# A change to a kernel

A Trainium2 kernel in raw Bass. Each change is traced through the code before it is run; then its result is given, and at the end why.

## The inputs

From the reference program:

~~~python
D_MODEL = 1024
BATCH = 1
SEQ = 512
DEPTH = 1
RET_HEADS = 4
RET_DK = 128
RET_DV = 256
RET_CHUNK = 128
ROPE_BASE = 10000.0
ATT_PATTERNS = ((128, 1), (512, 4), (2048, 16))
ATT_GROUPS = 3
ATT_HEADS_PER_GROUP = 4
ATT_HEADS = ATT_GROUPS * ATT_HEADS_PER_GROUP
ATT_DH = 128
ATT_QBLOCK = 128
REL_BUCKETS = 32
REL_MAX_EXACT = REL_BUCKETS // 2
REL_MAX_DIST = 2048
N_EXPERTS = 32
TOP_K = 4
D_EXPERT = D_MODEL
SWIGLU_LIMIT = 7.0
SWIGLU_ALPHA = 1.702
MOE_BLOCK = 128
EPS = 1e-6
GN_EPS = 1e-5
RET_QK_W = RET_HEADS * RET_DK
RET_V_W = RET_HEADS * RET_DV
ATT_W = ATT_HEADS * ATT_DH
ATT_OUT_W = ATT_HEADS_PER_GROUP * ATT_DH
IN_SPLITS = (RET_QK_W, RET_QK_W, RET_V_W, RET_V_W, ATT_W, ATT_W, ATT_W, D_MODEL, D_MODEL)
IN_W = 9728
MIX_WIDTH = D_MODEL
DA_HEADS = 4
DA_QK_DIM = 64
DA_V_DIM = 2 * DA_QK_DIM
DA_WIDTH = DA_HEADS * DA_V_DIM
GLA_HEADS = 4
GLA_V_DIM = 64
GLA_K_DIM = GLA_V_DIM // 2
GLA_WIDTH = GLA_HEADS * GLA_V_DIM
GLA_GATE_RANK = 16
GLA_GATE_NORM = 16.0
def setup_inputs(seed=0):
    out = dict(first_inputs(seed))
    for name, value in second_inputs(seed + 1).items():
        if name != "x":
            out[name + "_2"] = value
    for name, value in third_inputs(seed + 2).items():
        if name != "x":
            out[name + "_3"] = value
    return out
def setup_inputs(seed=0):
    import zlib
    import numpy as np
    out = dict(_drawn_inputs(seed))
    spreads = {}
    factors = {'b_mlp1': 5.074,
     'b_mlp2': 5.02,
     'rwkv_k_k_3': 6.966,
     'rwkv_ln_w_3': 8.0,
     'rwkv_ln_b_3': 8.0,
     'norm_final_3': 2.692}
    for name, (base, spread) in spreads.items():
        noise = np.random.default_rng([zlib.crc32(name.encode()), seed]).standard_normal(out[name].shape)
        drawn = base * np.exp(spread * noise) if base else spread * noise
        out[name] = jnp.asarray(drawn.astype(out[name].dtype))
    for name, factor in factors.items():
        out[name] = (out[name] * factor).astype(out[name].dtype)
    return out
~~~

## The kernel

This version passes the check below. Parts that the changes do not touch are left out, as marked.

~~~python
import math
from contextlib import ExitStack
from dataclasses import dataclass
from typing import Callable
import numpy as np
import concourse.bass as bass
from concourse import mybir
F32 = mybir.dt.float32
F32R = mybir.dt.float32r
I32 = mybir.dt.int32
ALU = mybir.AluOpType
ACT = mybir.ActivationFunctionType
AX = mybir.AxisListType.X
P = 128
D = 1024
S = 512
NT = S // P
# ... lines 18 to 23 left out
EXPERTS = 32
# ... lines 25 to 54 left out
class Kit:
# ... lines 56 to 60 left out
        self.ident = self.sb(ctx, "identity", [P, P])
        self.ones = self.sb(ctx, "ones", [P, P])
        self.ps = ctx.enter_context(nc.psum_tensor("psum", [P, 8, 512], F32))
# ... lines 64 to 75 left out
        self.loads, self.loads_n = self.sem("loads"), 0
# ... lines 77 to 81 left out
    def sb(self, ctx, name, shape, dt=F32):
        return ctx.enter_context(self.nc.sbuf_tensor(name, shape, dt))
    def gap(self, ctx, name, nbytes, side="left"):
        ctx.enter_context(self.nc.sbuf_tensor(f"{name}_gap", [P, nbytes // 4], F32, side=side))
# ... lines 86 to 146 left out
def linear(K, stage, kind, src, per_unit, act=None, dve=None, act_runs_ahead=2):
# ... lines 148 to 212 left out
class SplitAhead:
    def __init__(self, K, n):
        self.K, self.nc = K, K.nc
# ... lines 216 to 238 left out
    def make_low(self, po, n, place):
        raw, high, low = self.views(n, place)
        po.wait_ge(self.K.rounded, self.number(n, place))
        self.nc.gpsimd.tensor_tensor(low, raw, high.bitcast(F32), ALU.subtract).then_inc(self.K.split, 1)
# ... lines 243 to 261 left out
        K, nc = self.K, self.nc
# ... lines 263 to 281 left out
class SourceAhead(SplitAhead):
# ... lines 283 to 297 left out
    def low(self, ve, i):
        ve.wait_ge(self.a_high, i + 1)
        part = self.part_of(i)
        self.nc.vector.tensor_tensor(part[:, 1, :, :], self.src[:, 2 * i:2 * i + 2, :], part[:, 0, :, :].bitcast(F32),
                                     ALU.subtract).then_inc(self.a_split, 1)
    def products(self, pe):
        K, n, x = self.K, self.first, self.part_of(0)
# ... lines 305 to 313 left out
class SplitWeights(SplitAhead):
    def __init__(self, K, stage, last=None):
# ... lines 316 to 340 left out
    def used(self, ins, place):
# ... lines 342 to 386 left out
def linear_split(K, stage, kind, src, per_unit, act=None, dve=None, act_runs_ahead=2, paired=True, tiles=None,
                 after=None, guests=(), lead=None, parts=None, hold=False, loads=None, onward=None,
                 source=None):
# ... lines 390 to 548 left out
        def scalar(sc, follow=None):
# ... lines 550 to 561 left out
        def vector(ve, follow=None):
# ... lines 563 to 602 left out
class Columns:
    def __init__(self, K, name, vectors, ctx, cols=None):
        self.K, self.vectors, self.at, r = K, vectors, {}, 0
# ... lines 606 to 617 left out
    def pe(self, pe, bank):
        K, r = self.K, self.n
        pe.wait_ge(self.loaded, 16 * len(self.vectors))
        K.nc.tensor.transpose(K.ps[:, bank, 0:r], self.raw[0:r, :], K.ident[0:r, 0:r]).then_inc(self.turned, 1)
# ... lines 622 to 624 left out
class Norm:
    def __init__(self, K, name, ctx, scale, shift, dst=None, pair=None, xn=None, junk=None):
        self.K, self.nc, self.scale, self.shift, self.dst, self.pair = K, K.nc, scale, shift, dst, pair
        self.name, n_ = name, lambda s: K.sem(f"{name}_{s}")
# ... lines 629 to 648 left out
    def act_tiles(self, sc):
# ... lines 650 to 655 left out
        def root(t):
            sc.wait_ge(self.var, t + 1)
            nc.scalar.activation(self.sd[:, t:t + 1], ss[:, 0, t:t + 1], ACT.Sqrt, scale=1.0 / D).then_inc(self.root, 1)
        def scale(t):
# ... lines 660 to 777 left out
class Modulation:
    def __init__(self, K, stage, ctx, c_cols, bias_cols, bias, gates, mods, gains, vector, sections, chunk, part_banks,
                 total_banks):
        self.K, self.nc, self.c, self.bias_cols, self.bias = K, K.nc, c_cols, bias_cols, bias
        self.gates, self.mods, self.gains, self.sections, self.chunk = gates, mods, gains, sections, chunk
        self.part_banks, self.total_banks = part_banks, total_banks
        n_ = lambda s: K.sem(f"{stage}_{s}")
# ... lines 785 to 802 left out
    def act_begin(self, sc):
        self.nc.scalar.activation(self.cv, self.c, ACT.Sigmoid).then_inc(self.sig_done, 1)
    def dve_constants(self, ve):
        K, nc = self.K, self.nc
# ... lines 807 to 819 left out
        K, ahead = self.K, len(self.part_banks)
# ... lines 821 to 842 left out
    def dve_section(self, ve, i):
        K, nc, out, s = self.K, self.nc, self.total(i), self.sections[i]
        sec, half = s // 2, s % 2
        ve.wait_ge(self.summed, i + 1)
        if sec in (2, 5):
            ve.wait_ge(self.loaded, 16 * self.gate_loads)
            gate = self.gates[:, sec // 3, half * 512:(half + 1) * 512]
            nc.vector.tensor_tensor(gate, gate, out, ALU.add).then_inc(self.evac, 1)
            return
        nc.vector.tensor_tensor(self.diag[:, :, :], out.rearrange("p (k q) -> p k q", q=P),
                                K.ident[:, :].unsqueeze(1).to_broadcast([P, 4, P]), ALU.mult).then_inc(self.evac, 1)
# ... lines 854 to 927 left out
        self.K, self.nc, self.gain = K, K.nc, gain
        n_ = lambda s: K.sem(f"{name}_{s}")
# ... lines 930 to 972 left out
def leave_and_enter(K, C, key, C3, dst, pair, xg, tile, bias, lam, M):
    nc = K.nc
    n_ = lambda s: K.sem(f"turnover_{s}")
    first, scaled, second, summed, root, inverted = (
        n_(s) for s in ("first", "scaled", "second", "summed", "root", "inverted"))
    with ExitStack() as ctx:
# ... lines 979 to 983 left out
        with nc.Block() as block:
# ... lines 985 to 995 left out
            def _(sc):
# ... lines 997 to 1010 left out
                nc.scalar.activation(sd[:, :, :], sums[:, :, :], ACT.Sqrt, scale=1.0 / D).then_inc(root, 1)
# ... lines 1012 to 1058 left out
def add_residual(K, stage, src, per_unit, gate=None, norm=None, final=None, guests=(), lead=None, parts=None, loads=None,
                 onward=None, source=None):
    nc = K.nc
    tiles, after = K.sem(f"{stage}_tiles"), norm or final
# ... lines 1063 to 1118 left out
def retention(K, pair, retpair, spare, name, rel, hot, jobs):
# ... lines 1120 to 1126 left out
    with ExitStack() as ctx:
# ... lines 1128 to 1142 left out
        ps = K.ps
        with nc.Block() as block:
# ... lines 1145 to 1205 left out
            def _(sc):
# ... lines 1207 to 1211 left out
                for h in range(RH):
# ... lines 1213 to 1232 left out
                    nc.scalar.activation(sg[:, :, :].rearrange("p t n -> p (t n)"),
                                         ps[:, 6:8, :].rearrange("p t n -> p (t n)"), ACT.Sigmoid).then_inc(g_done, 1)
# ... lines 1235 to 1242 left out
            def _(ve):
                def low_output(h):
                    ve.wait_ge(out_done, h + 1)
                    nc.vector.tensor_tensor(retpair[:, 1, 2 * h:2 * h + 2, :], ps[:, 2:4, :],
                                            retpair[:, 0, 2 * h:2 * h + 2, :].bitcast(F32), ALU.subtract).then_inc(low_done, 1)
# ... lines 1248 to 1294 left out
class BiasTables:
    def __init__(self, K, name, ctx, rel, hot_dram, jobs, heads, bank, room):
        self.K, self.nc, self.rel, self.hot_dram, self.jobs, self.heads = K, K.nc, rel, hot_dram, jobs, heads
        n_ = lambda s: K.sem(f"{name}_{s}")
# ... lines 1299 to 1301 left out
        self.rows = K.nc.dram_tensor(f"{name}_rows", (heads, self.width), F32, kind="Internal").ap()
# ... lines 1303 to 1338 left out
        self.K, self.nc, n_ = K, K.nc, lambda s: K.sem(f"b2_lam_{s}")
# ... lines 1340 to 1354 left out
        K, nc, gq, lv = self.K, self.nc, self.gq, self.lv
# ... lines 1356 to 1364 left out
        K, nc = self.K, self.nc
# ... lines 1366 to 1368 left out
def dilated(K, pair, attT, T0, T12, M):
# ... lines 1370 to 1375 left out
    scale = float(P) ** -0.5
    ps = K.ps
    with ExitStack() as ctx:
# ... lines 1379 to 1388 left out
        with nc.Block() as block:
# ... lines 1390 to 1394 left out
            def _(pe):
# ... lines 1396 to 1404 left out
                def turn_output(u):
# ... lines 1406 to 1408 left out
                    nc.tensor.transpose(ps[:, 7, 0:P], o[:, :], K.ident[:, :]).then_inc(o_turned, 1)
# ... lines 1410 to 1467 left out
            def _(sc):
# ... lines 1469 to 1475 left out
                for h in range(AH):
# ... lines 1477 to 1497 left out
                    for c in range(4):
                        u = 4 * h + c
                        sc.wait_ge(maxed, u + 1)
                        nc.scalar.activation(s[:, u % 2, :], s[:, u % 2, :], ACT.Exp, bias=nm[:, u % 2:u % 2 + 1],
                                             scale=1.0, accum_out=l[:, u % 2:u % 2 + 1]).then_inc(softmax, 1)
# ... lines 1503 to 1518 left out
            def _(ve):
                def soften(u):
# ... lines 1521 to 1524 left out
                    nc.vector.scalar_tensor_tensor(s[:, u % 2, 0:S], ps[:, b, :], scale, T0[:, h, 3 - c:3 - c + S],
                                                   ALU.mult, ALU.add).then_inc(biased, 1)
                    nc.vector.scalar_tensor_tensor(s[:, u % 2, S:], ps[:, b + 1, 0:2 * P], scale, T12[:, h, :],
# ... lines 1528 to 1554 left out
class RouteTables:
    def __init__(self, K, ctx, leave, A, gates):
        right = lambda name, shape, dt=F32: ctx.enter_context(K.nc.sbuf_tensor(f"rt_{name}", shape, dt, side="right"))
        self.K, self.A, self.gates = K, A, gates
# ... lines 1559 to 1565 stand in the diff
        self.b1_high, self.b2_gated, self.b2_high = (K.sem(f"rt_{s}") for s in ("b1_high", "b2_gated", "b2_high"))
    def sp(self, sp):
        K, A = self.K, self.A
        K.load(sp, self.w[:, :, :], A["w_router"][0].rearrange("(k p) e -> p k e", p=P))
# ... lines 1570 to 1575 left out
        K.load(sp, self.slots[:, :], A["k_slots"])
# ... lines 1577 to 1580 left out
    def b1_part(self, i):
        return self.b1[:, :].rearrange("p (a n) -> p a n", n=512)[:, :, 256 * i:256 * i + 256]
    def act_step(self, sc, j, i):
        nc, raw = self.K.nc, self.b1_raw
        if (j, i) == (1, 2):
            sc.wait_ge(self.K.loads, self.K.loads_n)
            nc.scalar.activation(self.b1_part(0), raw[:, :, 0:256], ACT.Copy).then_inc(self.b1_high, 1)
            nc.scalar.activation(self.b1_part(1), raw[:, :, 256:512], ACT.Identity, scale=1.0,
                                 bias=self.K.ones[:, 0:1]).then_inc(self.b1_high, 1)
# ... lines 1590 to 1592 left out
    def dve_step(self, ve, j, i):
        K, nc, raw, slots = self.K, self.K.nc, self.b1_raw, self.slots
        if (j, i) == (1, 2):
            ve.wait_ge(K.loads, K.loads_n)
# ... lines 1597 to 1604 stand in the diff
                                    ALU.subtract)
            nc.vector.scalar_tensor_tensor(self.b1_part(1)[32:64], raw[32:64, :, 256:512], 1.0,
# ... lines 1607 to 1612 stand in the diff
    nc = K.nc
    A = K.A
    logit_done, masked, placed = K.sem("rt_logits"), K.sem("rt_masked"), K.sem("rt_placed")
# ... lines 1616 to 1620 left out
    posm, gate, gsplit, h_rows = mix.posm, mix.gate, mix.gsplit, mix.rows[0]
    X, B, gT, listing = mix.X, mix.B, mix.gT, mix.listing
# ... lines 1623 to 1625 left out
    with ExitStack() as ctx:
# ... lines 1627 to 1631 left out
        mask, before = K.sb(ctx, "rt_mask", [P, NT + 2, E]), K.sb(ctx, "rt_before", [P, NT + 1, E])
# ... lines 1633 to 1644 left out
        with nc.Block() as block:
# ... lines 1646 to 1653 left out
            def _(pe):
# ... lines 1655 to 1675 left out
                nc.tensor.matmul(counts, K.ones[:, :], before[:, :, :], start=False, stop=True).then_inc(placed, 1)
# ... lines 1677 to 1689 left out
                nc.tensor.matmul(listing, K.ones[:, :], spread[:, :, :], start=True, stop=True).then_inc(listed, 1)
# ... lines 1691 to 1697 left out
            def _(sc):
# ... lines 1699 to 1703 left out
                for t in range(NT):
                    if t == 2:
                        X.act_first_high(sc, 3)
                        sc.wait_ge(masked, 1)
                        nc.scalar.activation(gate[:, :, :], lg[:, :, :], ACT.Exp).then_inc(exp_out, 1)
# ... lines 1709 to 1716 left out
            def _(ve):
# ... lines 1718 to 1730 left out
                nc.vector.tensor_copy(B["ps_row"], R.slots[:, 5:6]).then_inc(X.esel, 1)
# ... lines 1732 to 1750 left out
                nc.vector.tensor_tensor(lg[:, :, :], lg[:, :, :], m8[:, :, 0:1].to_broadcast([P, NT, E]),
                                        ALU.subtract).then_inc(masked, 1)
# ... lines 1753 to 1760 left out
                K.dve_link(nc.vector.tensor_tensor(gsplit[:, :, 1, :], g, gsplit[:, :, 0, :].bitcast(F32), ALU.subtract))
                nc.vector.tensor_copy(B["gcol"][:, :, 2:4], gsplit[:, :, 0:2, 0:1].rearrange("p t s a -> p t (s a)").bitcast(F32))\
# ... lines 1763 to 1768 left out
                K.dve_link(nc.vector.tensor_scalar(posm[:, :, :], posm[:, :, :], 1.0, None, ALU.subtract))
                nc.vector.tensor_tensor(B["gcol"][:, :, 0:1], posm[:, :, 0:1], R.from_end[:, :].unsqueeze(2), ALU.subtract)
                nc.vector.tensor_tensor(B["pick"][:, :, :], posm[:, :, 0:1].to_broadcast([P, NT, CAP]),
# ... lines 1772 to 1776 left out
                nc.vector.tensor_tensor_scan(rank[:, :], K.ones[:, 0:E * spans], held[:, :], -1.0, ALU.mult, ALU.add)\
# ... lines 1778 to 1786 left out
                nc.vector.tensor_tensor(spread[:, :, :], K.ident[:, 0:SPILLS].unsqueeze(1).to_broadcast([P, 2, SPILLS]),
# ... lines 1788 to 1794 left out
                K.dve_link(nc.vector.tensor_copy(unit_e[:, :], unit_f[:, :]))
                K.dve_link(nc.vector.tensor_scalar(unit_last[:, :], rank[:, E * spans - 1:], float(EXPERTS), None,
                                                   ALU.add))
HALVES = 6
# ... lines 1799 to 1805 stand in the diff
        n_ = lambda s: K.sem(f"moe_{s}")
        self.used, self.high, self.low = n_("used"), n_("high"), n_("low")
        self.picked, self.placed, self.read, self.staged = n_("picked"), n_("placed"), n_("read"), n_("staged")
# ... lines 1809 to 1815 stand in the diff
        self.landed = [n_(f"landed{i}") for i in range(RING)]
        self.y_stored, self.gathering, self.scattering = n_("y_stored"), n_("gathering"), n_("scattering")
        self.first = K.stream.span["moe"][0]
    def ring_slot(self, chunk):
# ... lines 1820 to 1825 left out
    def act_high(self, sc, u, j):
        chunk = j // 2
        sc.wait_ge(self.landed[self.ring_slot(chunk)], u * 32 + 16 * (chunk // RING + 1))
        sc.wait_ge(self.used, u * PER + (j - HALVES + 1))
# ... lines 1830 to 1833 left out
    def dve_low(self, ve, u, j):
        ve.wait_ge(self.high, u * PER + (j + 2))
        flat = lambda a: a.rearrange("p a n -> p (a n)")
        high = flat(self.B["high"][:, j % HALVES:j % HALVES + 2, :]).bitcast(F32)
        self.nc.vector.tensor_tensor(flat(self.low_of(j, 2)), self.K.ring[:, self.ring_slot(j // 2), :], high,
                                     ALU.subtract).then_inc(self.low, 2)
    def wait_low(self, eng, u, j):
        eng.wait_ge(self.low, u * PER + (j + 1))
    def split(self, part, eng, u, js, ahead):
        for j in js:
            if j < PER:
                part(eng, u, j)
            elif ahead:
                part(eng, u + 1, j - PER)
    def dve_pick(self, ve, v, first=False):
        nc, B = self.nc, self.B
# ... lines 1850 to 1853 left out
        nc.vector.tensor_copy(B["gcol"][:, :, 2:4], B["ps_gate"][:, :, :, bass.ds(e, 1)].rearrange("p t s a -> p t (s a)"))
        nc.vector.scalar_tensor_tensor(B["gcol"][:, :, 0:1], pos, at, B["from_end"].unsqueeze(2), ALU.subtract, ALU.subtract)
        nc.vector.scalar_tensor_tensor(B["pick"][:, :, :], pos.to_broadcast([P, NT, CAP]), at,
                                       B["iota"].unsqueeze(1).to_broadcast([P, NT, CAP]), ALU.subtract, ALU.is_equal)\
            .then_inc(self.picked, 1)
    def dve_stage(self, ve, v, first=False):
        nc, B = self.nc, self.B
# ... lines 1861 to 1867 stand in the diff
        B = self.B
        self.nc.vector.tensor_scalar(B["esel"][:, :], B["ps_row"].to_broadcast([P, CAP]),
                                     B["unit_f"][:, bass.ds(v, 1)], None, ALU.is_equal).then_inc(self.esel, 1)
    def dve_xe_low(self, ve, v):
        B = self.B
        ve.wait_ge(self.xe_high, v + 1)
        flat = lambda part: B["xe"][:, part, :, :].rearrange("p k n -> p (k n)")
        self.nc.vector.tensor_tensor(flat(1), self.K.ps[:, 4:6, :].rearrange("p a n -> p (a n)"),
                                     flat(0).bitcast(F32), ALU.subtract).then_inc(self.xe, 1)
    def dve_y(self, ve, u, m):
        B = self.B
        if m == 0:
            ve.wait_ge(self.scattered, u * 16 + 16)
        ve.wait_ge(self.used, u * PER + (PER - 1 + m))
# ... lines 1882 to 1884 left out
    def dve_unit(self, ve, u, ahead=True):
        nc, B = self.nc, self.B
        def low(*js):
            self.split(self.dve_low, ve, u, js, ahead)
        def low_of_turned(c):
            ve.wait_ge(self.aT_high, u * 4 + (c + 1))
            out = B["aT"][:, :, 2 * c:2 * c + 2, :]
            nc.vector.tensor_tensor(out[:, 1, :, :].rearrange("p a b -> p (a b)"), self.K.ps[:, 3, 0:256],
                                    out[:, 0, :, :].rearrange("p a b -> p (a b)").bitcast(F32), ALU.subtract)\
                .then_inc(self.aT, 1)
        def clamp(c):
            ve.wait_ge(self.used, u * PER + (4 * c + 4))
# ... lines 1897 to 1908 stand in the diff
        low(8)
        multiply(0)
        if ahead:
# ... lines 1912 to 1940 left out
    def pool_gather(self, po, v, first=False):
# ... lines 1942 to 1945 left out
        self.nc.gpsimd.indirect_dma_start(self.B["xg"][:, :], None, self.B["h_rows"],
                                          bass.IndirectOffsetOnAxis(ap=self.B["source"][:, 0:1], axis=0))\
            .then_inc(self.gathered, 16)
    def pool_keep(self, po, u):
# ... lines 1950 to 1952 left out
        self.nc.gpsimd.tensor_copy(self.B["rows"][:, :], self.B["source"][:, :]).then_inc(self.kept, 1)
# ... lines 1954 to 1973 left out
        self.nc.scalar.activation(self.B["xe"][:, 0, :, :].rearrange("p k n -> p (k n)"),
                                  self.K.ps[:, 4:6, :].rearrange("p a n -> p (a n)"), ACT.Copy).then_inc(self.xe_high, 1)
    def act_unit(self, sc, u, ahead=True):
# ... lines 1977 to 2002 stand in the diff
        if ahead:
            self.act_xe(sc, u + 1)
        high(25, 26, 27, 28, 29)
    def pe_place(self, pe, v, first=False):
        nc, B = self.nc, self.B
        out = B["ps_place"]
# ... lines 2009 to 2017 stand in the diff
        for k in range(KD):
            ins = self.nc.tensor.transpose(self.K.ps[:, 4 + k // 4, (k % 4) * P:(k % 4 + 1) * P],
                                           self.B["xg"][:, k * P:(k + 1) * P], self.K.ident[:, :])
        ins.then_inc(self.x_turned, 1)
    def pe_unit(self, pe, u, ahead=True):
        nc, ps, B = self.nc, self.K.ps, self.B
        def turn(c):
            pe.wait_ge(self.act_done, u * 4 + (c + 5))
            pe.wait_ge(self.aT, u * 4 + (c + 4))
            for i in range(2):
                ins = nc.tensor.transpose(ps[:, 3, i * P:(i + 1) * P], B["a"][:, c % 2, i * P:(i + 1) * P],
                                          self.K.ident[:, :])
            ins.then_inc(self.a_turned, 1)
        def product(out, lhs, j, k0, started):
            pe.wait_ge(self.high, u * PER + (j + 1))
# ... lines 2033 to 2041 left out
            ins.then_inc(self.used, 1)
        pe.wait_ge(self.xe, u + 1)
        pe.wait_ge(self.esel, u + 1)
        for c in range(4):
            pe.wait_ge(self.act_done, u * 4 + (c + 3))
            nc.tensor.matmul(ps[:, c % 2, :], B["esel"][:, :], B["b1"][:, c * 512:(c + 1) * 512], start=True, stop=False)
# ... lines 2048 to 2066 left out
class Mixture:
    def __init__(self, K, ctx, R, units, rows, gates_f):
        sb = lambda name, shape, dt=F32: K.sb(ctx, f"moe_{name}", shape, dt)
        lane = lambda i: K.hT[:, i, :].rearrange("p (b n) -> p b n", b=2)
        self.units, self.rows = units, rows
        self.posm, self.gate = sb("posm", [P, NT, EXPERTS]), sb("gate", [P, NT, EXPERTS])
# ... lines 2073 to 2075 left out
        self.listing = table[:, 400:400 + 2 * SPILLS].rearrange("p (i s) -> p i s", i=2)
        B = {"ps_posm": table[:, 0:NT * EXPERTS].rearrange("p (t e) -> p t e", e=EXPERTS),
             "ps_gate": table[:, 128:384].rearrange("p (t s e) -> p t s e", s=2, e=EXPERTS),
# ... lines 2079 to 2086 stand in the diff
             "xe": sb("xe", [P, 2, KD, CAP], F32R),
             "aT": sb("aT", [P, 2, KD, CAP], F32R), "ye": sb("ye", [P, D]),
             "high": sb("high", [P, HALVES, HALF], F32R), "low0": sb("low0", [P, 2, HALF], F32R)}
        self.B, self.X = B, Experts(K, B)
# ... lines 2091 to 2102 left out
def mixture(K, mix):
# ... lines 2104 to 2107 left out
    assert last - first == RING and 12 % RING == 0 and PER % HALVES == 0 and PER % 6 == 0
    after, B, X, y_started, y_complete = SplitAhead(K, last), mix.B, mix.X, mix.y_started, K.sem("moe_y_complete")
    with ExitStack() as ctx:
        B["low1"] = K.sb(ctx, "moe_low1", [P, HALVES - 2, HALF], F32R)
        with nc.Block() as block:
# ... lines 2113 to 2144 left out
            def _(ve):
                n1 = ve.value_load(unit_last[0:1, 0:1], min_val=EXPERTS - 1, max_val=EXPERTS + SPILLS - 1)
                ve.nop().then_inc(X.act_done, 4)
# ... lines 2148 to 2190 left out
def block1(K):
    nc, A = K.nc, K.A
    with ExitStack() as ctx:
        gates = K.sb(ctx, "b1_gates", [P, 2, D])
# ... lines 2195 to 2202 left out
        with nc.sbuf_tensor("b1_merged", [P, KD, S], F32) as merged:
# ... lines 2204 to 2206 left out
            with ExitStack() as mid:
# ... lines 2208 to 2218 left out
                with nc.sbuf_tensor("b1_retpair", [P, 2, KD, S], F32R) as retpair:
# ... lines 2220 to 2224 left out
                with nc.sbuf_tensor("b1_attT", [P, AH, S], F32) as attT:
# ... lines 2226 to 2231 left out
                    with nc.sbuf_tensor("b1_gate_b", [P, KD, S], F32) as gb:
# ... lines 2233 to 2238 left out
                        source = SourceAhead(K, "w_o", merged, pair, 2)
# ... lines 2240 to 2245 left out
        with ExitStack() as mctx:
# ... lines 2247 to 2249 left out
            rows = [nc.dram_tensor(f"moe_{s}_rows", (ROWS, D), F32, kind="Internal").ap() for s in ("h", "y")]
# ... lines 2251 to 2294 left out
DH, DQK, DV = 4, 64, 128
GH, GDK, GDV, GC = 4, 32, 64, 64
# ... lines 2297 to 2321 left out
def group_norm(K, name, view, groups, width, eps, centre=False):
# ... lines 2323 to 2346 left out
def turn_tiles(K, name, sources, dests, scale=None):
# ... lines 2348 to 2365 left out
def diff_attention(K, name, qT, kT, v, TB, neg_lam, a_out, ss, M, G):
    nc, ps = K.nc, K.ps
# ... lines 2368 to 2372 left out
    with ExitStack() as ctx:
# ... lines 2374 to 2381 left out
        with nc.Block() as block:
# ... lines 2383 to 2429 left out
            def _(sc):
                def soften(u):
                    b, n = u % 2, (u % NT + 1) * P
                    sc.wait_ge(maxed, u + 1)
                    for m in range(2):
                        nc.scalar.activation(s[:, b, m, 0:n], s[:, b, m, 0:n], ACT.Exp, bias=nm[:, b, m:m + 1],
                                             scale=1.0, accum_out=l[:, b, m:m + 1]).then_inc(softmax, 1)
# ... lines 2437 to 2489 left out
        self.K = K
        sb = lambda name, shape: ctx.enter_context(K.nc.sbuf_tensor(f"tail_{name}", shape, F32, side="right"))
# ... lines 2492 to 2497 left out
        K, A = self.K, self.K.A
# ... lines 2499 to 2508 left out
def rest_projections(K, pair, rest, glrT, qk, qkT, gq):
    nc, ps = K.nc, K.ps
# ... lines 2511 to 2515 left out
    with ExitStack() as ctx:
# ... lines 2517 to 2521 left out
        with nc.Block() as block:
# ... lines 2523 to 2553 left out
            def _(sc):
# ... lines 2555 to 2569 left out
                for i in range(2 * DH):
                    sc.wait_ge(turned, i + 1)
                    nc.scalar.activation(qkT[:, i // DH, i % DH, :], ps[:, turn_bank[i], :], ACT.Identity,
                                         scale=gq if i < DH else 1.0, bias=0.0).then_inc(copied, 1)
# ... lines 2574 to 2591 left out
def mixture_tail(K, G, glrT, qk, rest, ss, pool_scale, mixedT):
    nc, ps = K.nc, K.ps
    zdone, absd, ln_in, lndone, la_ready, cum, after_ready, expd, decd, qk_ready, turned, qkT_ready, scored, masked = (
        K.sem(f"gla_{n}") for n in "z abs ln_in ln la cum after exp dec qk turned qkT scored masked".split())
# ... lines 2596 to 2604 left out
    with ExitStack() as ctx:
# ... lines 2606 to 2612 left out
        gate = K.sb(ctx, "gla_gate", [P, NT, GH * GDV])
# ... lines 2614 to 2620 left out
        with nc.Block() as block:
# ... lines 2622 to 2717 left out
            def _(sc):
                sc.wait_ge(absd, 1)
                nc.scalar.activation(flat(az), flat(az), ACT.Exp, scale=-1.0).then_inc(ln_in, 1)
# ... lines 2721 to 2726 left out
                nc.scalar.activation(flat(en), ps[:, 1, :], ACT.Exp, scale=-1.0).then_inc(expd, 1)
# ... lines 2728 to 2738 left out
                nc.scalar.activation(flat(gate), flat(gr), ACT.Sigmoid).then_inc(gated, 1)
# ... lines 2740 to 2831 left out
class Later:
    def __init__(self, K, ctx):
# ... lines 2834 to 2838 left out
        right = lambda name, shape: ctx.enter_context(K.nc.sbuf_tensor(f"b3_{name}", shape, F32, side="right"))
        cols = right("cols", [P, sum(v.shape[0] for _, v in vectors) // P])
        self.cols = Columns(K, "b3_cols", vectors, ctx, cols)
        self.gates = K.sb(ctx, "b3_gates", [P, 2, D])
# ... lines 2843 to 2845 left out
def block2(K):
    nc, A = K.nc, K.A
    with ExitStack() as ctx:
        K.later = Later(K, K.later_ctx)
# ... lines 2850 to 2854 left out
        with ExitStack() as mix:
# ... lines 2856 to 2860 left out
            right = mix.enter_context(ExitStack())
# ... lines 2862 to 2895 left out
        with nc.sbuf_tensor("b2_ffT", [P, FFN_T, S], F32) as ffT, ExitStack() as leave:
# ... lines 2897 to 2902 left out
HD = 64
# ... lines 2904 to 2906 left out
RW_T = 4
RW_H = 8
CT = P // RWKV_C
# ... lines 2910 to 2925 left out
class Prepare:
    def __init__(self, K, ctx, keep, feat, col):
        self.K, self.nc, self.feat, self.col = K, K.nc, feat, col
        n_ = lambda s: K.sem(f"rp_{s}")
        self.loaded, self.padded, self.folded, self.tanhd, self.turned, self.vcopied, self.squared = (
            n_(s) for s in ("loaded", "padded", "folded", "tanh", "turned", "vcopied", "squared"))
        self.summed, self.clamped, self.root, self.inverse, self.spread, self.unit = (
            n_(s) for s in ("summed", "clamped", "root", "inverse", "spread", "unit"))
# ... lines 2934 to 2937 left out
        right = lambda name, shape: keep.enter_context(K.nc.sbuf_tensor(f"b3_{name}", shape, F32, side="right"))
# ... lines 2939 to 2973 left out
    def pe_w(self, pe, w2):
        pe.wait_ge(self.tanhd, 1)
        pe.wait_ge(self.widened, 32)
        for c in range(RW_T):
            if c == 3:
                pe.wait_ge(self.clamped, 1)
# ... lines 2980 to 3007 left out
    def act_root(self, sc):
        sc.wait_ge(self.clamped, 1)
        self.nc.scalar.activation(self.rn, self.rn, ACT.Sqrt).then_inc(self.root, 1)
    def act_sigmoids(self, sc):
        nc = self.nc
        nc.scalar.activation(self.sgT[:, :], self.feat[:, 13, :], ACT.Sigmoid)
        for c in range(RW_T):
            sc.wait_ge(self.w_done, c + 1)
            nc.scalar.activation(self.ld[:, c, :], self.bank(c), ACT.Sigmoid, bias=self.one("w0", c)).then_inc(self.w_sig, 1)
        for c in range(RW_T):
            sc.wait_ge(self.a_done, c + 1)
            nc.scalar.activation(self.a[:, c, :], self.bank(c), ACT.Sigmoid, bias=self.one("a0", c)).then_inc(self.a_sig, 1)
# ... lines 3020 to 3022 left out
    def act_exps(self, sc, c):
        sc.wait_ge(self.scanned, c + 1)
        self.nc.scalar.activation(self.ld[:, c, :], self.a[:, c, :], ACT.Exp, scale=DECAY_SCALE).then_inc(self.grown, 1)
        sc.wait_ge(self.grown, c + 1)
        self.nc.scalar.activation(self.a[:, c, :], self.a[:, c, :], ACT.Exp, scale=-DECAY_SCALE).then_inc(self.shrunk, 1)
    def dve_begin(self, ve):
        K, nc = self.K, self.nc
        nc.vector.memset(self.hsel[:, 2:32], 0.0).then_inc(self.padded, 1)
        nc.vector.tensor_scalar(self.omk[:, :], self.col("k_a", RW_T), -1.0, 1.0, ALU.mult, ALU.add)
    def dve_clamp(self, ve):
        ve.wait_ge(self.summed, 1)
        self.nc.vector.tensor_scalar(self.rn, self.K.ps[:, 4, :], 1e-24, None, ALU.max).then_inc(self.clamped, 1)
# ... lines 3035 to 3073 left out
def forget_sums(K, fcols, neg_f, R):
    nc, ps, A = K.nc, K.ps, K.A
    absd, expd, lnd, spread, summed, loaded = (K.sem(f"ff_{n}") for n in "abs exp ln spread sum loaded".split())
    with ExitStack() as ctx:
# ... lines 3078 to 3082 left out
        with nc.Block() as block:
# ... lines 3084 to 3109 left out
            def _(sc):
                R.act_begin(sc)
                sc.wait_ge(absd, 1)
                nc.scalar.activation(az[:, :, :], az[:, :, :], ACT.Exp, scale=-1.0).then_inc(expd, 1)
# ... lines 3114 to 3132 left out
def causal_attention(K, qkT, v, neg_f, y, R):
    nc, ps, A = K.nc, K.ps, K.A
    scores, biased, diag, maxed, softmax, turned, pT_ready, av, stored = (
        K.sem(f"ca_{n}") for n in "scores biased diag maxed softmax turned pT av stored".split())
    U, PLAIN = 4 * NT, 2 * NT
    with ExitStack() as ctx:
# ... lines 3139 to 3144 left out
        with nc.Block() as block:
# ... lines 3146 to 3193 left out
            def _(sc):
                def soften(u):
                    n, b = (u % NT + 1) * P, u % 2
                    sc.wait_ge(maxed, u + 1)
                    for m in range(2):
                        src, scale = (s[:, b, m, 0:n], 1.0) if u < PLAIN else (ps[:, 2 * b + m, 0:n], float(HD) ** -0.5)
                        nc.scalar.activation(s[:, b, m, 0:n], src, ACT.Exp, bias=nm[:, b, m:m + 1],
                                             scale=scale, accum_out=l[:, u % 4, m:m + 1]).then_inc(softmax, 1)
# ... lines 3202 to 3262 left out
def shifted_features(K, pair, feat, mu):
    nc = K.nc
    with nc.sbuf_tensor("rw_prev", [P, 2, 2, S + 1], F32) as prev:
# ... lines 3266 to 3282 left out
def rwkv_scan(K, feat, beta, decay_end, vtok, y, bonus):
    nc, ps, A = K.nc, K.ps, K.A
    n_ = lambda s: K.sem(f"rs_{s}")
    ba_done, ka_done, turned, ba_read, ka_read, t_new, off_ready, xd, x_ready, tx = (
        n_(s) for s in "ba ka turned baread karead tnew off x xready tx".split())
    filled, taken, ud, at_ready, un_ready, corr_done, rt_ready, g_done, g_ready, ch, s_ready, yd, y_ready = (
        n_(s) for s in "fill taken u at un corr rt g gready chain state y yready".split())
    loads0, joining = K.loads_n, n_("joining")
    H, L, C, W = RW_H, len(LEVELS), RWKV_C, CT
# ... lines 3292 to 3297 left out
    with ExitStack() as ctx:
# ... lines 3299 to 3302 left out
        R = K.sb(ctx, "rs_R", [P, NT, H, P])
# ... lines 3304 to 3310 left out
        ident = mask(4 + L)
        eye = id2[:, :].unsqueeze(1).unsqueeze(1).to_broadcast([P, CT, RW_T, HD])
# ... lines 3313 to 3318 left out
        with nc.Block() as block:
# ... lines 3320 to 3488 left out
            def _(ve):
# ... lines 3490 to 3500 left out
                nc.vector.tensor_tensor(TT, ident, TT, ALU.subtract).then_inc(t_new, 1)
# ... lines 3502 to 3526 left out
                for t in range(NT):
                    ve.wait_ge(corr_done, NT)
                    r = rho[:, :, t * P:(t + 1) * P].rearrange("p c (a n) -> p c a n", n=C)
                    nc.vector.tensor_tensor(r, r, ps[:, 0:4, t * P:(t + 1) * P].rearrange("p a (c n) -> p c a n", n=C),
                                            ALU.subtract).then_inc(rt_ready, 1)
                for t in range(NT):
                    ve.wait_ge(g_done, 2 * (t // 2) + 2)
                    nc.vector.tensor_tensor(G[:, t * CT:(t + 1) * CT, :, :], eye,
                                            ps[:, 4:8, (t % 2) * 256:(t % 2) * 256 + 256]
                                            .rearrange("p a (c d) -> p a c d", d=HD), ALU.subtract).then_inc(g_ready, 1)
# ... lines 3537 to 3565 left out
def rwkv_finish(K, y, ya, R, col, out, source):
    nc, ps, A = K.nc, K.ps, K.A
    n_ = lambda s: K.sem(f"rf_{s}")
    loaded, ya_turned, ya_copied, v_turned, v_ready, gate_done = (
        n_(s) for s in ("loaded", "yaturned", "yacopied", "vturned", "vready", "gate"))
    centred, squared, var, root, normed, y_turned, scaled = (
        n_(s) for s in ("centred", "squared", "var", "root", "normed", "yturned", "scaled"))
# ... lines 3573 to 3575 left out
    with ExitStack() as ctx:
        g2 = K.sb(ctx, "rf_g2", [P, 512])
        sq = K.sb(ctx, "rf_sq", [P, NT, 512])
        vT, gate = (K.sb(ctx, f"rf_{s}", [P, RW_T, S]) for s in ("vT", "gate"))
# ... lines 3580 to 3680 left out
def conv_up(K, stage, ctx, pair, cw, ffT):
# ... lines 3682 to 3684 left out
    copied, conv, sig, made = (K.sem(f"cu_{n}") for n in "copied conv sig made".split())
# ... lines 3686 to 3753 left out
def block3(K):
    nc, A = K.nc, K.A
    with ExitStack() as ctx:
        gates, mods, col = K.later.gates, K.later.mods, K.later.col
        ya, ffn = K.sb(ctx, "b3_ya", [P, NT, 512]), ctx.enter_context(ExitStack())
        with ExitStack() as mix:
# ... lines 3760 to 3782 left out
            source = SourceAhead(K, "b3_out", K.hT, pair, 2)
# ... lines 3784 to 3808 left out
def shape_constants():
# ... lines 3810 to 3845 left out
    for win in WINDOWS:
        inside = (f - p >= 0) & (f - p < win)
        eye = (p == f).astype(np.float32)
        head = inside / np.minimum(f + 1, win).astype(np.float32) - eye
        before = ((f + P - p) < win) / np.float32(win)
# ... lines 3851 to 3865 left out
def expert_layout(w1, b1, w2):
    w1 = w1[0].reshape(EXPERTS, 2, 4, P, 4, 256, 2).transpose(0, 4, 1, 3, 2, 6, 5).reshape(EXPERTS, 8, P, SLOT)
    w2 = w2[0].reshape(EXPERTS, 4, 2, P, 2, 512).transpose(0, 1, 3, 4, 2, 5).reshape(EXPERTS, 4, P, SLOT)
    b1 = b1[0].reshape(EXPERTS, 4, 256, 2).transpose(0, 1, 3, 2).reshape(EXPERTS, 2 * D)
# ... lines 3870 to 3877 left out
        K = Kit(nc, ctx, A, out, stream)
# ... lines 3879 to 3908 left out
~~~

## The check

Each version is built for the chip and then run in the instruction-level simulator with its race detector on. The run must end, and the outputs must be finite and agree with the reference within bounds. A version can fail by a data race, a semaphore race, a deadlock, NaN or inf, wrong values, a read of memory that it has not written, or a refusal by the build. The simulator fills memory that was never written with NaN and refuses most reads of bytes that still belong to an earlier tile.

## Change 1, to the kernel above

~~~diff
--- before.py
+++ after.py
@@ -1559,7 +1559,6 @@
         self.w, self.b, self.tri = right("w", [P, KD, EXPERTS]), right("b", [P, EXPERTS]), right("tri", [P, P])
         self.code, self.number = right("code", [P, 2, EXPERTS * (S // CAP - 1)]), right("number", [P, EXPERTS])
         self.iota, self.from_end, self.slots = right("iota", [P, CAP]), right("from_end", [P, NT]), right("slots", [P, 8])
-        self.eye, self.slot_base = right("eye", [P, P], F32R), right("slot_base", [P, 4], F32R)
         self.esel, self.gcol = right("esel", [P, CAP], F32R), right("gcol", [P, NT, 4], F32R)
         self.b1, self.b2 = right("b1", [P, 2 * D], F32R), right("b2", [3 * EXPERTS, D], F32R)
         self.b1_raw, self.b2_raw = K.sb(leave, "rt_b1_raw", [P, 4, 512]), K.sb(leave, "rt_b2_raw", [3 * EXPERTS, D])
@@ -1597,8 +1596,6 @@
             nc.vector.tensor_tensor(self.b2_raw[:, :], self.b2_raw[:, :], self.gates[0:3 * EXPERTS, :], ALU.mult)\
                 .then_inc(self.b2_gated, 1)
             nc.vector.tensor_copy(self.gcol[:, :, 0:2], slots[:, 1:3].unsqueeze(1).to_broadcast([P, NT, 2]))
-            nc.vector.tensor_copy(self.slot_base[:, :], slots[:, 0:4])
-            nc.vector.tensor_copy(self.eye[:, :], K.ident[:, :])
             nc.vector.tensor_scalar(self.esel[:, :], slots[:, 5:6].to_broadcast([P, CAP]), 0.0, None, ALU.is_equal)
             ve.wait_ge(self.b1_high, 2)
             nc.vector.tensor_tensor(self.b1_part(0)[32:64], raw[32:64, :, 0:256], self.b1_part(0)[32:64].bitcast(F32),
@@ -1607,6 +1604,7 @@
                                            self.b1_part(1)[32:64].bitcast(F32), ALU.add, ALU.subtract)
         if (j, i) == (2, 0):
             ve.wait_ge(self.b2_high, 1)
+            nc.vector.tensor_scalar(self.gates, self.gates, 1.0 / ALPHA, None, ALU.mult)
             nc.vector.tensor_tensor(self.b2[64:96, :], self.b2_raw[64:96, :], self.b2[64:96, :].bitcast(F32),
                                     ALU.subtract)
 def route(K, R, mix):
@@ -1799,7 +1797,7 @@
 PER = 2 * 12
 ROWS = S + P
 LIMIT, ALPHA = 7.0, 1.702
-SIG_LIMIT = 1.0 / (1.0 + math.exp(-ALPHA * LIMIT))
+GLU_LIMIT = ALPHA * LIMIT / (1.0 + math.exp(-ALPHA * LIMIT))
 class Experts:
     def __init__(self, K, bufs):
         self.K, self.nc, self.B = K, K.nc, bufs
@@ -1809,7 +1807,7 @@
         self.esel = n_("esel")
         self.gathered, self.scattered = K.moe_gathered, K.moe_scattered
         self.x_turned, self.xe_high, self.xe = n_("x_turned"), n_("xe_high"), n_("xe")
-        self.clamped, self.sig, self.act_done = n_("clamped"), n_("sig"), n_("act_done")
+        self.clamped, self.glu, self.act_done = n_("clamped"), n_("glu"), n_("act_done")
         self.kept, self.aimed, self.retired = n_("kept"), n_("aimed"), n_("retired")
         self.a_turned, self.aT_high, self.aT = n_("a_turned"), n_("aT_high"), n_("aT")
         self.y_ready = n_("y_ready")
@@ -1861,7 +1859,8 @@
         ve.wait_ge(self.placed, v + 1)
         if not first:
             ve.wait_ge(self.kept, v)
-        nc.vector.tensor_scalar(B["source"][:, :], B["ps_place"][:, 0:1], -1.0, None, ALU.mult)
+        nc.vector.scalar_tensor_tensor(B["source"][:, :], B["ps_place"][:, 0:1], -1.0, B["slot_base"], ALU.mult,
+                                       ALU.subtract)
         nc.vector.tensor_reduce(B["gate_u"][:, bass.ds(v, 1)], B["ps_place"][:, 2:4], AX, ALU.add)\
             .then_inc(self.staged, 1)
     def dve_esel(self, ve, v):
@@ -1897,12 +1896,9 @@
             nc.vector.tensor_scalar(B["lin"][:, c % 2, :], self.K.ps[:, c % 2, 256:512], 1.0 + LIMIT, 1.0 - LIMIT,
                                     ALU.min, ALU.max).then_inc(self.clamped, 1)
         def multiply(c):
-            ve.wait_ge(self.sig, u * 4 + (c + 1))
-            ve.wait_ge(self.clamped, u * 8 + (2 * c + 1))
-            nc.vector.scalar_tensor_tensor(B["glu"][:, c % 2, :], B["sig"][:, c % 2, :], SIG_LIMIT, B["lin"][:, c % 2, :],
-                                           ALU.min, ALU.mult).then_inc(self.clamped, 1)
-            ve.wait_ge(self.clamped, u * 8 + (2 * c + 2))
-            nc.vector.scalar_tensor_tensor(B["a"][:, c % 2, :], self.K.ps[:, c % 2, 0:256], LIMIT, B["glu"][:, c % 2, :],
+            ve.wait_ge(self.glu, u * 4 + (c + 1))
+            ve.wait_ge(self.clamped, u * 4 + (c + 1))
+            nc.vector.scalar_tensor_tensor(B["a"][:, c % 2, :], B["glu"][:, c % 2, :], GLU_LIMIT, B["lin"][:, c % 2, :],
                                            ALU.min, ALU.mult).then_inc(self.act_done, 1)
         low(6)
         clamp(0)
@@ -1977,26 +1973,26 @@
         nc, B = self.nc, self.B
         def high(*js):
             self.split(self.act_high, sc, u, js, ahead)
-        def sigmoid(c):
-            sc.wait_ge(self.clamped, u * 8 + (2 * c + 1))
+        def gate(c):
+            sc.wait_ge(self.clamped, u * 4 + (c + 1))
             sc.wait_ge(self.act_done, u * 4 + (c + 3))
-            nc.scalar.activation(B["sig"][:, c % 2, :], self.K.ps[:, c % 2, 0:256], ACT.Sigmoid, scale=ALPHA)\
-                .then_inc(self.sig, 1)
+            nc.scalar.activation(B["glu"][:, c % 2, :], self.K.ps[:, c % 2, 0:256], ACT.Silu, scale=ALPHA)\
+                .then_inc(self.glu, 1)
         def turned(c):
             sc.wait_ge(self.a_turned, u * 4 + (c + 5))
             nc.scalar.activation(B["aT"][:, 0, 2 * c:2 * c + 2, :].rearrange("p a b -> p (a b)"),
                                  self.K.ps[:, 3, 0:256], ACT.Copy).then_inc(self.aT_high, 1)
-        nc.scalar.activation(B["unused"], self.K.ones[:, 0:1], ACT.Sigmoid)
+        nc.scalar.activation(B["unused"], self.K.ones[:, 0:1], ACT.Silu)
         high(6, 7, 8, 9)
-        sigmoid(0)
+        gate(0)
         high(10, 11, 12, 13)
-        sigmoid(1)
+        gate(1)
         turned(0)
         high(14, 15, 16, 17)
-        sigmoid(2)
+        gate(2)
         turned(1)
         high(18, 19, 20, 21)
-        sigmoid(3)
+        gate(3)
         turned(2)
         high(22, 23, 24)
         turned(3)
@@ -2009,9 +2005,8 @@
         pe.wait_ge(self.picked, v + 1)
         if not first:
             pe.wait_ge(self.staged, v)
-        nc.tensor.matmul(out, B["eye"][:, :], B["slot_base"][:, :], start=True, stop=False)
         for t in range(NT):
-            ins = nc.tensor.matmul(out, B["pick"][:, t, :], B["gcol"][:, t, :], start=False, stop=(t == NT - 1))
+            ins = nc.tensor.matmul(out, B["pick"][:, t, :], B["gcol"][:, t, :], start=(t == 0), stop=(t == NT - 1))
         ins.then_inc(self.placed, 1)
     def pe_x_turn(self, pe, v):
         pe.wait_ge(self.gathered, v * 16 + 16)
@@ -2079,8 +2074,8 @@
              "ps_row": table[:, 384:385], "ps_place": table[:, 388:392], "from_end": R.from_end[:, :],
              "unit_e": unit_e, "unit_f": unit_f, "unit_at": unit_at, "gates_f": gates_f,
              "h_rows": rows[0], "y_rows": rows[1], "iota": R.iota[:, :],
-             "sig": lane(4), "glu": lane(5), "lin": lane(6), "a": lane(7),
-             "b1": R.b1, "eye": R.eye, "slot_base": R.slot_base, "unused": R.slots[:, 7:8],
+             "glu": lane(5), "lin": lane(6), "a": lane(7),
+             "b1": R.b1, "slot_base": R.slots[:, 0:1], "unused": R.slots[:, 7:8],
              "gate_u": sb("gate_u", [P, EXPERTS + SPILLS + 1]), "gcol": R.gcol,
              "pick": sb("pick", [P, NT, CAP], F32R), "esel": R.esel, "source": sb("source", [P, 1], I32),
              "rows": sb("rows", [P, 1], I32), "target": sb("target", [P, 1], I32), "xg": sb("xg", [P, D]),
~~~

### Trace

1. Hunks, in diff order.
- RouteTables loses `eye` and `slot_base` on the right side of SBUF.
- `dve_step` (1,2) loses the two copies that filled them. Step (2,0) gains an in-place scaling of `self.gates` by 1/ALPHA.
- `SIG_LIMIT` becomes `GLU_LIMIT`; semaphore `sig` becomes `glu`.
- `dve_stage` subtracts `B["slot_base"]` from the negated `ps_place` column 0.
- `multiply` becomes one op, so `clamped` is incremented once per chunk instead of twice.
- ACT's `sigmoid` becomes `gate`, writing Silu into `B["glu"]` (`lane(5)`); the preload also uses Silu.
- `pe_place` drops the identity matmul; `start` moves to t == 0.
- The buffer table drops "sig" and "eye"; "slot_base" is now `R.slots[:, 0:1]`.

2. Is removing the tiles safe? `eye` is 512 bytes and `slot_base` 16 bytes per partition, so space only shrinks. Their printed uses were the two copies, the identity matmul and the two dictionary entries, all removed or replaced. Other uses inside left-out ranges cannot be seen. Neighbouring right-side tiles move, and no printed line fixes an address there.

3. Place arithmetic. Before, column 0 held slots0 + sum over t of pick·gcol0, and source was its negative. Now source = (sum · -1.0) - slots0, the same number. An empty slot has sum 0 and gives -slots0 in both.

Do columns 2 and 3 lose a base? They formerly received `slots[:, 2:4]`, and `gate_u` adds both columns. A nonzero base there would have put a constant into every gate of the passing version unless the two cancelled, so its contribution was nil. Column 1 loses slots1, but the only printed readers take columns 0 and 2:4. No printed line is harmed.

4. Operands of the new `scalar_tensor_tensor`: one PSUM input [P,1], one SBUF input [P,1], an immediate, and an int32 SBUF output. The Trainium skill's PSUM page allows VectorE at most one tensor input from PSUM, and there is exactly one.

Who writes `slots[:, 0:1]`? `K.load(sp, self.slots[:, :], A["k_slots"])` does, and DVE waits `K.loads` at (1,2). ACT's dummy output goes to `slots[:, 7:8]`, which is other bytes. `R.slots` was already used as "unused" in the mixture, so its life reaches far enough.

5. `pe_place`. With NT = 4, t=0 has start True and t=1..3 accumulate, with stop at t=3. Does start wipe the bank's other tables? Per the Trainium skill's PSUM page it clears the bits of the whole bank, not data, and the old identity matmul had start=True in the same bank at the same point. No group opens in between. The removed block carried no wait; `picked` and `staged` still precede. Columns 0 to 3 of gcol are all written: `gcol[:, :, 0:2]` at (1,2), then 0:1 and 2:4 before `picked`.

6. The activation mathematics. ACT produces silu(αx) = αx·sigmoid(αx). The old value was min(x,7)·min(sig, sig(7α)). For αx ≤ 0 Silu is not positive, so the cap never acts. For αx > 0 it increases, so the cap 7α·sig(7α) acts exactly at x = 7. The new `a` is thus α times the old one. lin, clamped to [-6, 8], is unchanged.

7. Does the α come back out? The added line scales `self.gates` by 1/α. `gates[0:3*EXPERTS, :]` times the 2-D `b2_raw` shows that it is one [P, D] slice. The b2 product read it unscaled at (1,2), so the bias stays right, since b2 never passes through `a`. The expert product must meet the scaled slice as `gates_f`; lines 1882 to 1884 and the Mixture call are left out. That b2 is gated by the same slice makes this the natural reading.

ALPHA is a module global defined later in the file, but it is looked up only at call time.

8. Is the scaling ordered with the earlier read of gates? The b2 product increments `b2_gated`; ACT derives the high part from the gated `b2_raw` and increments `b2_high`; DVE does `ve.wait_ge(self.b2_high, 1)` first. ACT's wait on `b2_gated` is in left-out lines, but the split needs it. The next DVE op touches only b2 and b2_raw, not gates. Readers in the mixture lie in a later `nc.Block`, with later linked DVE work between. Could the residual stage read this slice concurrently? It is the expert gate, and no printed line has that stage reading it.

9. Counts on `clamped`. Unit 0: clamp(0) makes 1; gate(0) waits 1 and multiply(0) waits 1. Chunk 3 makes 4, and both wait 4. Unit 1 chunk 0 makes 5, and both wait 1·4+1 = 5. The last chunk of unit u reaches 4u+4. glu counts alike. All waits match, and only one engine increments each semaphore.

10. Reuse of `glu[c % 2]`. ACT waits `act_done` ≥ 4u+c+3. With the preset of 4, multiply(c-2) of unit u brings it to 4+4u+c-1 = 4u+c+3. So ACT overwrites only after the reader of that half has finished. For unit 0, c=0 needs 3 and c=1 needs 4, both met by the preset. At unit 1, c=0 needs 7, which is multiply(2) of unit 0, with the same half 0.

11. `lin[c % 2]` loses the old intermediate wait. clamp(c) waits `used` ≥ 24u+4c+4; PE reached that only after its own wait `act_done` ≥ 4u+c+3, so multiply(c-2) has read lin. The chain replaces the removed one.

12. PSUM bank c%2. DVE reads columns 256:512 in clamp, then ACT reads 0:256 after `clamped`, so the two engines never overlap there. multiply now reads only SBUF. PE refills the bank for chunk c+2 after multiply(c), which waited for `glu` and `clamped`. This rules out both a bank collision and an early overwrite.

13. Could `a[c % 2]` be rewritten while PE still transposes it? multiply's order after clamp(c) is kept, and so is the clamp's wait on `used`; no wait tied to the transposes was removed. PE's turn order is in left-out lines.

14. Is Silu legal on ACT? The Trainium skill's ScalarE page lists `Silu` with `func(scale * in + bias)`, PSUM input allowed. Its table arrives through the build's placed load, as for Sigmoid. Whether the simulator evaluates it is not shown by any line; the printed kernel used Sigmoid everywhere, which leaves some doubt.

15. Weighing. No certain fault was found. The riskiest accesses are ACT's write of `glu` and the scaling of gates; `sc.wait_ge(self.act_done, u * 4 + (c + 3))` closes the first and the wait on `b2_high` the second. What remains is whether Silu is supported, and the hidden use of `gates_f`. The forecast is a pass.

Verdict before the run: it passes the check (chance of passing: 83 in 100).

### Result

The version passed the check. It also gave the right result on a Trainium2 chip.

## Why change 1 passed

A near version failed with a data race:

~~~text
RaceCondition: Single-core race (core 0)
WRITE(b1_gates) without proper synchronization with prior op READ(b1_gates) which is DVE instruction #275, but this WRITE is only synchronized with DVE instructions through #274.
Prior Instruction I-5462 : DVE TensorTensor wait:S[loads]>=320 out=[dt.float32@rt_b2_raw_set:[[1024, 96], [1, 1024]]] in=[dt.float32@rt_b2_raw_set:[[1024, 96], [1, 1024]], dt.float32@b1_gates_set+1024:[[2048, 96], [1, 1024]]] op=AluOpType.mult  update:S[rt_b2_gated]++1
[cut]
~~~

From that version to this one:

~~~diff
--- before.py
+++ after.py
@@ -1604,6 +1604,6 @@
                                            self.b1_part(1)[32:64].bitcast(F32), ALU.add, ALU.subtract)
         if (j, i) == (2, 0):
+            ve.wait_ge(self.b2_high, 1)
             nc.vector.tensor_scalar(self.gates, self.gates, 1.0 / ALPHA, None, ALU.mult)
-            ve.wait_ge(self.b2_high, 1)
             nc.vector.tensor_tensor(self.b2[64:96, :], self.b2_raw[64:96, :], self.b2[64:96, :].bitcast(F32),
                                     ALU.subtract)
@@ -1975,5 +1975,5 @@
             self.split(self.act_high, sc, u, js, ahead)
         def gate(c):
-            sc.wait_ge(self.used, u * PER + (4 * c + 4))
+            sc.wait_ge(self.clamped, u * 4 + (c + 1))
             sc.wait_ge(self.act_done, u * 4 + (c + 3))
             nc.scalar.activation(B["glu"][:, c % 2, :], self.K.ps[:, c % 2, 0:256], ACT.Silu, scale=ALPHA)\
~~~

The likeliest place to break was the added in-place write `nc.vector.tensor_scalar(self.gates, self.gates, 1.0 / ALPHA, None, ALU.mult)`. The b2 product, an earlier op on the same engine, reads that slice unscaled.

In the near version this write stood before `ve.wait_ge(self.b2_high, 1)`. The message names the write to `b1_gates` against the read by DVE instruction #275, I-5462, whose update is `rt_b2_gated`; the write was ordered only through #274. The rule comes from the message: DVE queue order alone did not order this write behind the earlier read.

Here the wait comes first. `b2_high` is raised after ACT's split of the gated b2, so the product has finished; ACT's own wait on `b2_gated` is left out, and the clean run supports it.

The other differing line makes `gate` wait on `clamped` instead of `used`. With `used`, ACT's read of columns 0:256 and the clamp's read of 256:512 could meet in bank c%2, likely a collision: the Trainium skill's PSUM page counts reads against reads. The message does not name that pair, so that line alone is not run. Now `sc.wait_ge(self.clamped, u * 4 + (c + 1))` puts ACT behind the clamp, and `multiply` reads only SBUF.

The trace in hindsight. The forecast was right. Step 8 decided it, tracing the b2 product through `b2_gated` and `b2_high` to the scaling; step 12 closed the bank shared by the clamp and ACT. The recounts hold: `clamped` 1 to 4 in unit 0 and 5 at unit 1's first chunk, `act_done` 7 at that same point. Steps 7, 8 and 13 rested partly on left-out lines: the use of `gates_f`, ACT's wait on `b2_gated`, and the turn order. The result settles the doubt over Silu, in the simulator and on the chip, and shows that the scale is taken back out. The near message also confirms the slice, at `b1_gates_set+1024`.

To carry over. When a change scales a buffer in place on the engine that read it earlier, check that a wait or an explicit drain covering that read stands before the write. When two engines read one PSUM bank, check that the second waits for the first's read, not only for the matmul.
